# A change to a kernel

A Trainium2 kernel in raw Bass. Each change is traced through the code before it is run; then its result is given, and at the end why.

## The inputs

From the reference program:

~~~python
D_MODEL = 2048
BATCH = 1
SEQ = 256
DEPTH = 2
N_DIFF_HEADS = 4
DIFF_HEAD_DIM = 128
DIFF_V_DIM = 2 * DIFF_HEAD_DIM
N_DIFF_MAPS = 2 * N_DIFF_HEADS
Q_BLOCK = 128
N_RET_HEADS = 4
RET_KEY_DIM = 256
RET_V_DIM = 256
RET_CHUNK = 128
ROPE_BASE = 10000.0
NUM_BUCKETS = 32
MAX_DISTANCE = 128
POOL_WINDOWS = (2, 4, 8, 16)
N_POOL_GROUPS = 4
POOL_GROUP_DIM = D_MODEL // N_POOL_GROUPS
D_FF = 5632
CONV_WIDTH = 3
EPS = 1e-6
NEG_INF = -1e30
DIFF_QK_WIDTH = N_DIFF_HEADS * 2 * DIFF_HEAD_DIM
DIFF_V_WIDTH = N_DIFF_HEADS * DIFF_V_DIM
RET_QK_WIDTH = N_RET_HEADS * RET_KEY_DIM
RET_V_WIDTH = N_RET_HEADS * RET_V_DIM
IN_SPLITS = (DIFF_QK_WIDTH, DIFF_QK_WIDTH, DIFF_V_WIDTH,
             RET_QK_WIDTH, RET_QK_WIDTH, RET_V_WIDTH, RET_V_WIDTH)
IN_WIDTH = sum(IN_SPLITS)
MIX_WIDTH = DIFF_V_WIDTH + RET_V_WIDTH
N_PAR_LAYERS = (DEPTH + 1) // 2
N_POOL_LAYERS = DEPTH // 2
kernel_name = "hybrid_diffattn_retention_pool_convffn"
_drawn_inputs = setup_inputs
def setup_inputs(seed: int = 0) -> dict:
    key = jax.random.key(seed)
    ks = jax.random.split(key, 20)
    f32 = jnp.float32
    nrm = lambda k, shape, s: jax.random.normal(k, shape, f32) * s
    return {
        "x": nrm(ks[0], (BATCH, SEQ, D_MODEL), 1.0),
        "rel_bias": nrm(ks[1], (NUM_BUCKETS, N_DIFF_MAPS), 0.5),
        "mix_norm": 1.0 + nrm(ks[2], (DEPTH, D_MODEL), 0.02),
        "ffn_norm": 1.0 + nrm(ks[3], (DEPTH, D_MODEL), 0.02),
        "final_norm": 1.0 + nrm(ks[4], (D_MODEL,), 0.02),
        "w_in": nrm(ks[5], (N_PAR_LAYERS, D_MODEL, IN_WIDTH), D_MODEL ** -0.5),
        "w_out": nrm(ks[6], (N_PAR_LAYERS, MIX_WIDTH, D_MODEL), MIX_WIDTH ** -0.5),
        "lam_q1": nrm(ks[7], (N_PAR_LAYERS, DIFF_HEAD_DIM), 0.1),
        "lam_k1": nrm(ks[8], (N_PAR_LAYERS, DIFF_HEAD_DIM), 0.1),
        "lam_q2": nrm(ks[9], (N_PAR_LAYERS, DIFF_HEAD_DIM), 0.1),
        "lam_k2": nrm(ks[10], (N_PAR_LAYERS, DIFF_HEAD_DIM), 0.1),
        "diff_subln": 1.0 + nrm(ks[11], (N_PAR_LAYERS, DIFF_V_DIM), 0.02),
        "pool_w": nrm(ks[12], (N_POOL_LAYERS, N_POOL_GROUPS, POOL_GROUP_DIM, POOL_GROUP_DIM), POOL_GROUP_DIM ** -0.5),
        "pool_scale": 1.0 + nrm(ks[13], (N_POOL_LAYERS, D_MODEL), 0.02),
        "w_up": nrm(ks[14], (DEPTH, D_MODEL, 2 * D_FF), D_MODEL ** -0.5),
        "conv_w": nrm(ks[15], (DEPTH, CONV_WIDTH, 2 * D_FF), CONV_WIDTH ** -0.5),
        "conv_b": nrm(ks[16], (DEPTH, 2 * D_FF), 0.01),
        "w_down": nrm(ks[17], (DEPTH, D_FF, D_MODEL), D_FF ** -0.5),
    }
def setup_inputs(seed=0):
    import zlib
    import numpy as np
    out = dict(_drawn_inputs(seed))
    spreads = {}
    factors = {'ffn_norm': 3.319,
     'final_norm': 2.865,
     'lam_k1': 3.146,
     'lam_q2': 3.07,
     'diff_subln': 5.341,
     'pool_scale': 4.934,
     'conv_b': 6.905}
    for name, (base, spread) in spreads.items():
        noise = np.random.default_rng([zlib.crc32(name.encode()), seed]).standard_normal(out[name].shape)
        drawn = base * np.exp(spread * noise) if base else spread * noise
        out[name] = __import__('jax').numpy.asarray(drawn.astype(out[name].dtype))
    for name, factor in factors.items():
        out[name] = (out[name] * factor).astype(out[name].dtype)
    return out
~~~

## The kernel

This version passes the check below. Parts that the changes do not touch are left out, as marked.

~~~python
import math
from contextlib import ExitStack
import concourse.bass as bass
from concourse import mybir
ALU = mybir.AluOpType
ACT = mybir.ActivationFunctionType
AX = mybir.AxisListType
F32 = mybir.dt.float32
F32R = mybir.dt.float32r
P = 128
EPS = 1e-6
LAM_INIT = 0.8 - 0.6 * math.exp(-0.3 * 0)
POOL_WINDOWS = (2, 4, 8, 16)
RAW_SLOTS = 4
KT = 4
def trunk_kernel(nc, xT, rel_bias, norm_g, w_in, w_out, lam, subln, pool_w, pool_scale,
                 w_up, conv, w_down, bucket_onehot, rot_cos, rot_sin, decay, pool_matrix, ident_in, flip_in, outT):
    D, S = xT.shape
    DT = D // P
    DEPTH = w_up.shape[0]
    FF = w_down.shape[1]
    FT = FF // P
    COLS = KT * P
    PAIRS = FF // COLS
    DN_UNITS = FF // COLS
    DN_GROUPS = D // COLS
    UP_UNITS = D // COLS
    BD = rel_bias.shape[1]
# ... lines 29 to 37 left out
    ACCS = [(G, 2 * half, 4 * G + 2 * half, 2) for G, (_, kind) in enumerate(GROUPS) if kind == "f" for half in range(2)]
    ACCS += [(G, 0, 4 * G, 4) for G, (_, kind) in enumerate(GROUPS) if kind != "f"]
    ACCS.sort()
    ACC_AT = {a[2]: i for i, a in enumerate(ACCS)}
# ... lines 42 to 46 left out
    U_UP = [U_OUT + 16, 0]
    U_DN = [U_UP[0] + 8 * PAIRS, 0]
    U_POOL = U_DN[0] + DN_UNITS * DN_GROUPS
    U_UP[1] = U_POOL + 4
    U_DN[1] = U_UP[1] + 8 * PAIRS
    G_OUT = ACC_OUT[-1]
    G_UP = [G_OUT + 4, 0]
    G_DN = [G_UP[0] + 2 * PAIRS, 0]
    G_POOL = G_DN[0] + DN_GROUPS
    G_UP[1] = G_POOL + 4
    G_DN[1] = G_UP[1] + 2 * PAIRS
# ... lines 58 to 68 left out
    SQ_ADDS = [5, 5, 7, 5, 4]
    SQ_BASE = [sum(SQ_ADDS[:n]) for n in range(6)]
# ... lines 71 to 75 left out
    TURN = 32
    NEAR = [P + w for w in POOL_WINDOWS]
    ctx = ExitStack()
    with ctx:
        mixer = ExitStack()
        def sb(name, shape, dt=F32, stack=ctx):
            return stack.enter_context(nc.sbuf_tensor(name, shape, dt))
# ... lines 83 to 85 left out
        hi = sb("hi", [P, KT, COLS], F32R)
        lo = sb("lo", [P, KT, COLS], F32R)
        sqacc = sb("sqacc", [P, 4, S])
        sqt = sb("sqt", [P, 4, S])
        rstd = sb("rstd", [P, S + 2])
        rms = sb("rms", [P, S + 2])
        gains = sb("gains", [P, 5, DT])
# ... lines 93 to 95 left out
        ones = sb("ones", [P, P])
        eps = sb("eps", [P, 1])
        spare = sb("spare", [P, 1])
        ident = sb("ident", [P, P])
        with mixer:
# ... lines 101 to 103 left out
            bias = sb("bias", [P, BD, S], stack=mixer)
# ... lines 105 to 127 left out
        gate = bias
        CONSTS = [(relb[0:NB, :], rel_bias), (onehot[:, :], bucket_onehot), (lamv[:, :], lam),
                  (ident[:, :], ident_in), (flip[:, :], flip_in), (sub[:, :], subln)]
# ... lines 131 to 136 left out
        yv = sb("yv", [P, 4, S])
        yg = sb("yg", [P, 4, S])
        z_of = [t.rearrange("p (t k) s -> p t (k s)", t=2) for t in (yv, yg, u, yv)]
        ps = ctx.enter_context(nc.psum_tensor("ps", [P, 8, 512], F32))
        def sem(name):
            return ctx.enter_context(nc.semaphore(name))
# ... lines 143 to 147 left out
        table_in = sem("table_in")
        raw_full = [sem(f"raw_full{i}") for i in range(RAW_SLOTS)]
        hi_done = sem("hi_done")
        lo_done = sem("lo_done")
        w_used = sem("w_used")
        evacuated = sem("evacuated")
        h_hi = sem("h_hi")
# ... lines 155 to 162 stand in the diff
        setup = sem("setup")
        strip_mm = sem("strip_mm")
        strip_sb = sem("strip_sb")
        strip_out = sem("strip_out")
        bias_in = sem("bias_in")
        sqo_folded = sem("sqo_folded")
        lam_prod = sem("lam_prod")
# ... lines 170 to 197 left out
        x_half = sem("x_half")
# ... lines 199 to 209 left out
        quad_in = [sem(f"quad_in{i}") for i in range(4)]
        y0 = sem("y0")
        y1 = sem("y1")
        y2 = sem("y2")
        silu_done = sem("silu_done")
        gated = sem("gated")
        act_hi = sem("act_hi")
# ... lines 217 to 232 stand in the diff
        turned_v = yv[:, :, :].rearrange("p q e -> p (q e)")
# ... lines 234 to 239 stand in the diff
        def acc_banks(i):
            return ps[:, 2 * (i % 2):2 * (i % 2) + 2, :]
        def by_block(view):
            return view.rearrange("p t (b s) -> p t b s", b=2)
        def mirrored(view):
            return by_block(view)[:, :, :, ::-1]
        def acc_out(i):
            G, t, _, _ = ACCS[i]
            return gate[:, 4 * (G - 12) + t:4 * (G - 12) + t + 2, :]
        def wide_bank(G):
            return 4 - 4 * (G % 2)
# ... lines 251 to 256 left out
        def _(sp):
            def unit(view, k0, cols, u, slot, first):
                if first is not None:
                    sp.wait_ge(lo_done, first)
                sp.dma_start(raw[:, slot], view[:, k0:k0 + KT, cols]).then_inc(raw_full[slot], 16)
            def tiles(w):
                return w.rearrange("(k p) f -> p k f", p=P)
            def free_at(u, j):
                return KT * (u + (min(j - 2, 0) if j < RAW_SLOTS else j - 3))
            def move_quads(n):
                for k, G in enumerate(QUAD_GROUPS):
                    if n == 4 * G + 8:
                        sp.wait_ge(rows_turned, k + 1)
                        for b in range(4):
                            for q in range(4):
                                sp.dma_start(quads_u[q * TURN:(q + 1) * TURN, b * S:(b + 1) * S],
                                             turned_u[b * TURN:(b + 1) * TURN, q * S:(q + 1) * S]).then_inc(quad_there[b], 16)
            win = tiles(w_in[0])
            for n in range(U_OUT):
                c, kind = GROUPS[n // 4]
                move_quads(n)
                if kind == "f":
                    c += HALF * (n % 4 // 2)
                    sp.wait_ge(lo_done, KT * (n - 3))
# ... lines 281 to 283 left out
                if n == 9:
                    for dst, src in TABLES:
                        sp.dma_start(dst, src).then_inc(table_in, 16)
                if n < 2:
                    for kt in range(KT):
                        t = 4 * n + kt
                        if t:
                            sp.dma_start(x[:, t], tiles(xT)[:, t]).then_inc(x_piece(n, kt), 16)
                        sp.dma_start(raw[:, n, kt], win[:, t, c:c + COLS]).then_inc(w_piece(n, kt), 16)
                        if not t:
                            sp.dma_start(x[:, t], tiles(xT)[:, t]).then_inc(x_piece(n, kt), 16)
                    continue
                if n < 4:
                    sp.dma_start(x[:, 4 * n:4 * n + 4], tiles(xT)[:, 4 * n:4 * n + 4]).then_inc(x_in[n], 16)
                unit(win, 4 * (n % 4), slice(c, c + COLS), n, n % 4, KT * (n - 3) if n >= 4 else None)
                if n == 4:
                    for dst, src in CONSTS:
                        sp.dma_start(dst, src).then_inc(c_in, 16)
            wout = tiles(w_out[0])
            for n in range(16):
                g = n // 4
                if n in (8, 12):
                    sp.wait_ge(m_turned, n // 4 - 1)
                    for b in range(4):
                        for q in range(4):
                            sp.dma_start(quads_m[q * TURN:(q + 1) * TURN, b * S:(b + 1) * S],
                                         turned_m[b * TURN:(b + 1) * TURN, q * S:(q + 1) * S]).then_inc(m_in[b], 16)
                move_quads(U_OUT + n)
                unit(wout, 4 * (n % 4), slice(g * COLS, (g + 1) * COLS), U_OUT + n, n % 4, KT * (U_OUT + n - 3))
            for l in range(DEPTH):
                if l == 1:
                    for g in range(4):
                        unit(tiles(pool_w[0, g]), 0, slice(0, COLS), U_POOL + g, g, free_at(U_POOL, g))
                wup, wdn = tiles(w_up[l]), tiles(w_down[l])
                def up_units(i):
                    for gt in range(2):
                        for j in range(UP_UNITS):
                            n = U_UP[l] + 4 * gt + j
                            unit(wup, KT * j, bass.ds(i * COLS + gt * FF, COLS), n, j, i * (8 * KT) + KT * (n - 3))
                up_units(0)
                sp.wait_ge(evacuated, G_UP[l] + 1)
                for b in range(4):
                    for q in range(4):
                        sp.dma_start(quads_v[q * TURN:(q + 1) * TURN, b * S:(b + 1) * S],
# ... lines 328 to 347 stand in the diff
                for kt in range(KT):
                    pe.wait_ge(lo_done, base + KT * n + kt + 1)
                    if ready is not None:
                        ready(kt)
                    mv = moving(kt)
                    def wide(m):
                        pe.matmul(ps[:, bank + m, :], hi[:, kt, m * P:(m + 1) * P], mv, start=first and kt == 0,
                                  stop=False, skip_group_check=True)
                    def narrow(m):
                        return pe.matmul(ps[:, bank + m, S:2 * S], lo[:, kt, m * P:(m + 1) * P], mv[:, 0:S],
                                         start=False, stop=last and kt == KT - 1, skip_group_check=True)
                    if in_rows is None or kt in in_rows:
                        for row in (0, 2):
                            wide(row)
                            wide(row + 1)
                            narrow(row)
                            mm = narrow(row + 1)
                    else:
                        for m in range(4):
                            wide(m)
                            mm = narrow(m)
# ... lines 369 to 425 stand in the diff
                    for a in range(2):
                        mv = h[:, 8 * j + 2 * kt + a, :]
                        for m in range(2):
                            c = slice(a * HALF + m * P, a * HALF + (m + 1) * P)
                            pe.matmul(acc[:, m, :], hi[:, kt, c], mv, start=first and kt == 0 and a == 0, stop=False,
                                      skip_group_check=True)
                        for m in range(2):
                            c = slice(a * HALF + m * P, a * HALF + (m + 1) * P)
                            mm = pe.matmul(acc[:, m, S:2 * S], lo[:, kt, c], mv[:, 0:S], start=False,
                                           stop=last and kt == KT - 1 and a == 1, skip_group_check=True)
                    mm.then_inc(w_used, 1)
            def narrow_unit(n, acc, first, last):
                for kt in range(KT):
                    t = KT * n + kt
                    xh, xl = h[:, t, 0:S], h[:, t, S:2 * S]
                    pe.wait_ge(lo_done, t + 1)
                    pe.wait_ge(h_hi, t + 1)
                    for m in range(4):
                        c, out = slice(m * P, (m + 1) * P), acc[:, m // 2, (m % 2) * S:(m % 2 + 1) * S]
                        pe.matmul(out, hi[:, kt, c], xh, start=first and kt == 0 and m % 2 == 0, stop=False,
                                  skip_group_check=True)
                        pe.matmul(out, lo[:, kt, c], xh, start=False, stop=False, skip_group_check=True)
                    pe.wait_ge(h_lo, t + 1)
                    for m in range(4):
                        c, out = slice(m * P, (m + 1) * P), acc[:, m // 2, (m % 2) * S:(m % 2 + 1) * S]
                        mm = pe.matmul(out, hi[:, kt, c], xl, start=False, stop=last and kt == KT - 1,
                                       skip_group_check=True)
                    mm.then_inc(w_used, 1)
            def token_unit(n, acc, first, last, j, ready=None, src=h, base=0):
                for kt in range(KT):
                    pe.wait_ge(lo_done, base + KT * n + kt + 1)
                    if ready is not None:
                        ready(kt)
                    for t in range(2):
                        xh = src[:, KT * j + kt, t * P:(t + 1) * P]
                        xl = src[:, KT * j + kt, S + t * P:S + (t + 1) * P]
                        pe.matmul(acc[:, t, :], xh, hi[:, kt, :], start=first and kt == 0, stop=False,
                                  skip_group_check=True)
                        pe.matmul(acc[:, t, :], xh, lo[:, kt, :], start=False, stop=False, skip_group_check=True)
                        mm = pe.matmul(acc[:, t, :], xl, hi[:, kt, :], start=False, stop=last and kt == KT - 1,
                                       skip_group_check=True)
                    mm.then_inc(w_used, 1)
            def sum_squares(n, bank):
                pe.wait_ge(sq_added, SQ_BASE[n + 1])
                if n != 2:
                    mm = pe.matmul(ps[:, bank, 0:S], ones[:, :], sqacc[:, 0, :], start=True, stop=True,
                                   skip_group_check=True)
                if n in (0, 2):
                    for t in range(2):
                        mm = pe.matmul(ps[:, bank, S + t:S + t + 1], sqacc[:, 0, t * P:(t + 1) * P], ones[:, 0:1],
                                       start=n == 2 and t == 0, stop=True, skip_group_check=True)
                mm.then_inc(norm_sum, 1)
            def scores(a):
# ... lines 479 to 486 left out
                for m in range(2):
                    t = 2 * (a % 2) + m
                    pe.matmul(ps[:, 4 + m, 0:S], q[:, t, P:2 * P], k[:, t, :], start=True, stop=True,
                              skip_group_check=True)
                    mm = pe.matmul(ps[:, 4 + m, S:S + P], q[:, t, 0:P], k[:, t, 0:P], start=False, stop=True,
                                   skip_group_check=True)
                mm.then_inc(score_mm, 1)
            def turn(a):
# ... lines 495 to 497 left out
                for c in range(3):
                    mm = pe.matmul(ps[:, 6, c * P:(c + 1) * P], am[:, c * P:(c + 1) * P], flip[:, :], start=c == 0,
                                   stop=True, skip_group_check=True)
                mm.then_inc(turned, 1)
            def attend(a):
# ... lines 503 to 507 left out
                for t in range(2):
                    c = slice((a % 2) * HEAD_V + t * P, (a % 2) * HEAD_V + (t + 1) * P)
                    o = ps[:, 7, t * S:(t + 1) * S]
                    pe.matmul(o[:, 0:P], v[:, 0, c], amT[:, 2 * P:3 * P], start=t == 0, stop=True,
                              skip_group_check=True)
                    pe.matmul(o[:, P:2 * P], v[:, 0, c], amT[:, 0:P], start=False, stop=False, skip_group_check=True)
                    mm = pe.matmul(o[:, P:2 * P], v[:, 1, c], amT[:, P:2 * P], start=False, stop=True,
                                   skip_group_check=True)
                mm.then_inc(head_mm, 1)
            def head_squares(n):
# ... lines 518 to 522 left out
                pe.matmul(ps[:, 6, 0:S], ones[:, :], sqo[:, 0, :], start=True, stop=True,
                          skip_group_check=True).then_inc(ssq_mm, 1)
            def ret_scores(r):
# ... lines 526 to 531 left out
                for t in range(2):
                    i = 2 * (r % 2) + t
                    pe.matmul(ps[:, 4, 0:S], k[:, i, 0:P], q[:, i, :], start=t == 0, stop=t == 1,
                              skip_group_check=True)
                    mm = pe.matmul(ps[:, 4, S:S + P], k[:, i, P:2 * P], q[:, i, P:2 * P], start=False, stop=t == 1,
                                   skip_group_check=True)
                mm.then_inc(rscore_mm, 1)
            def retain(r):
# ... lines 540 to 543 left out
                for t in range(2):
# ... lines 545 to 547 left out
                    mm = pe.matmul(o[:, P:2 * P], v[:, 1, c], sc[:, 0, S:S + P], start=False, stop=True,
                                   skip_group_check=True)
# ... lines 550 to 556 left out
            for n in range(U_OUT):
                G, j = divmod(n, 4)
# ... lines 559 to 589 left out
            for g in range(4):
                G = G_OUT + g
                pe.wait_ge(evacuated, G - 1)
# ... lines 593 to 604 left out
            for l in range(DEPTH):
                if l == 1:
                    def pool_tokens(g):
# ... lines 608 to 611 left out
                        for m in range(4):
                            c = slice(m * P, (m + 1) * P)
                            out = ps[:, b + m // 2, (m % 2) * S:(m % 2 + 1) * S]
                            pe.matmul(out[:, 0:NEAR[g]], z[:, 0, c], pool_m[:, g, 0:NEAR[g]], start=m % 2 == 0, stop=False,
                                      skip_group_check=True)
                            mm = pe.matmul(out[:, P:2 * P], z[:, 1, c], pool_m[:, g, S:S + P], start=False, stop=True,
                                           skip_group_check=True)
                        mm.then_inc(pooled_mm, 1)
# ... lines 620 to 634 left out
                def up(i, first):
                    for gt in range(2):
                        G = G_UP[l] + gt
                        pe.wait_ge(evacuated, i * 2 + G - (2 if first and gt == 0 and l == 1 else 1))
                        for j in range(UP_UNITS):
                            def split(kt):
                                pe.wait_ge(h_lo, H_BASE[2 * l + 1] + KT * j + kt + 1)
                            token_unit(U_UP[l] + 4 * gt + j, ps[:, wide_bank(G):wide_bank(G) + 2, :], j == 0,
# ... lines 643 to 645 left out
                            if first and gt == 1 and j == 0:
                                sum_squares(2 * l + 1, wide_bank(G_UP[l]) + 3)
                up(0, True)
                pe.wait_ge(rms_done, 2 * l + 2)
                with pe.Fori(1, PAIRS) as i:
                    up(i, False)
                for g in range(DN_GROUPS):
                    G = G_DN[l] + g
                    pe.wait_ge(evacuated, G - 1)
# ... lines 655 to 667 stand in the diff
            def w_hi(n, base, slot, uses, between=None):
                sc_e.wait_ge(raw_full[slot], uses)
                for kt in range(KT):
                    if n:
                        sc_e.wait_ge(w_used, base + KT * (n - 1) + kt + 1)
                    a_.activation(hi[:, kt, :], raw[:, slot, kt, :], ACT.Copy).then_inc(hi_done, 1)
                    if between is not None:
                        between(kt)
            def h_one(g, m, gain):
                t = g * 4 + m
                a_.activation(h[:, t, 0:S], x[:, t, :], ACT.Copy, scale=gains[:, gain, t:t + 1]).then_inc(h_hi, 1)
# ... lines 679 to 693 left out
            def square(n, g):
                if g >= 2:
                    sc_e.wait_ge(sq_added, SQ_BASE[n] + g - 1)
# ... lines 697 to 699 left out
                a_.activation(dst[:, :, :], x[:, 4 * g:4 * g + 4, :], ACT.Square).then_inc(sq_ready, 1)
            def root(n, bank):
                sc_e.wait_ge(norm_sum, n + 1)
                w = NORM_COLS[n]
                a_.activation(rms[:, w], ps[:, bank, w], ACT.Sqrt, scale=1.0 / D, bias=eps[:, :]).then_inc(rms_done, 1)
            def exps(a):
                sc_e.wait_ge(negmaxed, a + 1)
                for b, cols in enumerate((slice(0, S), slice(S, S + P))):
                    for m in range(2):
                        i = 2 * b + m
                        a_.activation(sc[:, m, cols], sc[:, m, cols], ACT.Exp, bias=negmx[:, i:i + 1],
                                      accum_out=den[:, i:i + 1]).then_inc(exped, 1)
            def keep_turned(a):
# ... lines 713 to 715 left out
                a_.activation(amT[:, :], ps[:, 6, 0:384], ACT.Copy).then_inc(turned_sb, 1)
            def keep_head(n):
# ... lines 718 to 721 left out
                a_.activation(heads[:, 2 * i:2 * i + 2, :], ps[:, 7, :].rearrange("p (t s) -> p t s", t=2),
                              ACT.Copy).then_inc(head_kept, 1)
                if n:
                    sc_e.wait_ge(ssq_mm, n)
                a_.activation(sqo[:, :, :], ps[:, 7, :].rearrange("p (t s) -> p t s", t=2),
                              ACT.Square).then_inc(head_kept, 1)
            def head_root(lo_h, hi_h):
                sc_e.wait_ge(ssq_kept, hi_h)
                c = slice(lo_h % 4, lo_h % 4 + hi_h - lo_h)
                a_.activation(ssq[:, c, :], ssq[:, c, :], ACT.Sqrt, scale=1.0 / HEAD_V, bias=eps[:, :]).then_inc(head_rms, 1)
# ... lines 732 to 866 left out
            for l in range(DEPTH):
                if l == 1:
                    def project_out(g, ts=range(2)):
# ... lines 870 to 872 left out
                        for t in ts:
                            a_.activation(z_of[g][:, t, :], ps[:, POOL_BANKS[g] + t, :], ACT.Copy,
                                          scale=rstd[:, S + t:S + t + 1]).then_inc(z_ready, 1)
# ... lines 876 to 953 left out
                for j in range(DN_UNITS):
# ... lines 955 to 959 left out
                    w_hi(U_DN[l] + j, 0, j % 4, 16 * (R_DN[l][j % 4] + j // 4 + 1), spread)
                    if j == 0:
                        rows_away(G_DN[l] - 1)
# ... lines 963 to 966 left out
                def weigh(kt, g):
                    t = 4 * g - 4 + kt
                    sc_e.wait_ge(sq_ready, 4 * 4 + g)
                    a_.activation(x[:, t, :], x[:, t, :], ACT.Copy, scale=gains[:, 4, t:t + 1]).then_inc(weighted, 1)
                for g in range(1, DN_GROUPS):
                    for j in range(DN_UNITS):
# ... lines 973 to 976 left out
                        if j == 7 and l == 0 and g == 3:
                            a_.activation(spare[:, :], eps[:, :], ACT.Sqrt)
                        if j == 6 and l == 1:
                            between = lambda kt: weigh(kt, g)
                        w_hi(U_DN[l] + j, g * (DN_UNITS * KT), s, (g * DN_USES[s] + (R_DN[l][s] + j // 4 + 1)) * 16,
                             between)
                        if j == 5:
# ... lines 984 to 1009 stand in the diff
                for kt in kts:
                    ve.wait_ge(hi_done, base + KT * n + kt + 1)
                    ve.tensor_tensor(lo[:, kt, :], raw[:, slot, kt, :], hi[:, kt, :].bitcast(F32),
                                     ALU.subtract).then_inc(lo_done, 1)
                    if between is not None:
                        between(kt)
            def add_squares(n, g):
                ve.wait_ge(sq_ready, 4 * n + g + 1)
                if g > 1:
                    ve.wait_ge(sq_added, SQ_BASE[n] + g - 1)
                ve.tensor_tensor(sqacc[:, :, :], sqacc[:, :, :], sqt[:, :, :], ALU.add).then_inc(sq_added, 1)
            def fold_squares(n):
                ve.wait_ge(sq_added, SQ_BASE[n] + SQ_GROUPS[n] - 1)
                ve.tensor_tensor(sqacc[:, 0:2, :], sqacc[:, 0:2, :], sqacc[:, 2:4, :], ALU.add).then_inc(sq_added, 1)
                ve.wait_ge(sq_added, SQ_BASE[n] + SQ_GROUPS[n])
                ve.tensor_tensor(sqacc[:, 0, :], sqacc[:, 0, :], sqacc[:, 1, :], ALU.add).then_inc(sq_added, 1)
            def fold_last(step):
                if step == 0:
                    ve.wait_ge(sq_ready, 4 * 3)
                    ve.tensor_tensor(sqt[:, 0:2, :], sqt[:, 0:2, :], sqt[:, 2:4, :], ALU.add).then_inc(sq_added, 1)
                if step == 1:
                    ve.wait_ge(sq_added, SQ_BASE[3] - 2)
                    ve.tensor_tensor(sqt[:, 0, :], sqt[:, 0, :], sqt[:, 1, :], ALU.add).then_inc(sq_added, 1)
                if step == 2:
                    ve.wait_ge(sq_added, SQ_BASE[3] - 1)
                    ve.tensor_tensor(sqacc[:, 0, :], sqacc[:, 0, :], sqt[:, 0, :], ALU.add).then_inc(sq_added, 1)
            def h_lo_group(n, g, gain, ms=range(4)):
                for m in ms:
                    t = 4 * g + m
                    ve.wait_ge(h_hi, H_BASE[n] + t + 1)
                    ve.scalar_tensor_tensor(h[:, t, S:2 * S], x[:, t, :], gains[:, gain, t:t + 1],
                                            h[:, t, 0:S].bitcast(F32), ALU.mult, ALU.subtract).then_inc(h_lo, 1)
# ... lines 1042 to 1052 left out
            def take_out(i):
                G, t, n, units = ACCS[i]
                acc = acc_banks(i)
                kind = GROUPS[G][1]
                if kind == "t":
                    ve.wait_ge(w_used, KT * (n + units))
# ... lines 1059 to 1067 left out
                ve.tensor_tensor(dst, dst, acc[:, :, S:2 * S], ALU.add).then_inc(half_sum, 1)
                ve.wait_ge(half_sum, halves)
                ve.tensor_tensor(dst, dst, rstd_2, ALU.mult).then_inc(evacuated, 1)
            def turn_rows(G):
                ve.wait_ge(w_used, KT * (4 * G + 4))
                rows = acc_banks(ACC_AT[4 * G]).rearrange("p t (m q f) -> p q (t m) f", m=4, q=4)
# ... lines 1074 to 1368 left out
            def add_down(l, g):
                ve.wait_ge(w_used, KT * (U_DN[l] + DN_UNITS * (g + 1)))
                b, xs = wide_bank(G_DN[l] + g), x[:, 4 * g:4 * g + 4, :]
# ... lines 1372 to 1374 left out
            for l in range(DEPTH):
                if l == 1:
                    def pool_out(g):
                        ve.wait_ge(pooled_mm, g + 1)
                        b = POOL_BANKS[g]
                        for m in range(4):
                            t = 4 * g + m
                            last = ve.scalar_tensor_tensor(x[:, t, :], ps[:, b + m // 2, (m % 2) * S:(m % 2 + 1) * S],
# ... lines 1383 to 1452 left out
                for j in range(DN_UNITS):
                    w_lo(U_DN[l] + j, 0, j % 4)
                    if j == 0:
                        turn_up(KT * U_DN[l], G_DN[l] - 1)
# ... lines 1457 to 1469 left out
                for g in range(1, DN_GROUPS):
                    for j in range(DN_UNITS):
                        between = None
                        if 1 <= j <= 4:
                            between = lambda kt: turn_down(l, g - 1, 4 * (j - 1) + kt)
                        if j == 7 and l == 0:
                            between = lambda kt: h_lo_group(2, g - 1, 2, [kt])
                        w_lo(U_DN[l] + DN_UNITS * g + j, 0, j % 4, between=between)
                        if j == 4:
                            add_turned(l, g - 1)
                        if j == 8 and g > 1:
# ... lines 1481 to 1508 stand in the diff
            rot_n = [0]
            def rotate(buf, i):
                t1, t2 = buf[:, 2 * i, :], buf[:, 2 * i + 1, :]
                def mark(ins):
                    ins.then_inc(rotA, 1)
                    rot_n[0] += 1
                if rot_n[0]:
                    pool_e.wait_ge(rotated, rot_n[0])
                g_.tensor_tensor(rot[:, 0, :], t1, cos[:, :], ALU.mult)
                g_.tensor_tensor(rot[:, 1, :], t2, sin[:, :], ALU.mult)
                g_.tensor_tensor(rot[:, 2, :], t1, sin[:, :], ALU.mult)
                mark(g_.tensor_tensor(t2, t2, cos[:, :], ALU.mult))
                pool_e.wait_ge(rotA, rot_n[0])
                g_.tensor_tensor(t1, rot[:, 0, :], rot[:, 1, :], ALU.subtract)
                g_.tensor_tensor(t2, rot[:, 2, :], t2, ALU.add).then_inc(rotated, 1)
            pool_e.wait_ge(table_in, 16 * N_TABLE)
            for part in range(2):
                pool_e.wait_ge(evacuated, 10 + 5 * part + 2)
                rotate(qb[part], 0)
                rotate(qb[part], 1)
# ... lines 1529 to 1540 stand in the diff
    dist = 255 - np.arange(span)
    d = np.maximum(dist, 0)
    large = 16 + (np.log(np.maximum(d, 1).astype(np.float32) / np.float32(16)) / np.float32(math.log(max_dist / 16))
                  * np.float32(nb - 16)).astype(np.int32)
    bucket = np.where(d < 16, d, np.minimum(large, nb - 1))
    onehot = np.zeros((nb + 1, span), np.float32)
    onehot[bucket[dist >= 0], np.nonzero(dist >= 0)[0]] = 1.0
    onehot[nb, dist < 0] = -1e30
# ... lines 1549 to 1556 left out
    return {
# ... lines 1558 to 1562 left out
        "ident": np.eye(128, dtype=np.float32),
# ... lines 1564 to 1570 left out
    S = a["x"].shape[1]
# ... lines 1572 to 1607 left out
~~~

## The check

Each version is built for the chip and then run in the instruction-level simulator with its race detector on. The run must end, and the outputs must be finite and agree with the reference within bounds. A version can fail by a data race, a semaphore race, a deadlock, NaN or inf, wrong values, a read of memory that it has not written, or a refusal by the build. The simulator fills memory that was never written with NaN and refuses most reads of bytes that still belong to an earlier tile.

## Change 1, to the kernel above

~~~diff
--- before.py
+++ after.py
@@ -155,8 +155,6 @@
         h_lo = sem("h_lo")
         sq_ready = sem("sq_ready")
         sq_added = sem("sq_added")
-        sq_folded = sem("sq_folded")
-        early_added = sem("early_added")
         norm_sum = sem("norm_sum")
         rms_done = sem("rms_done")
         rstd_ready = sem("rstd_ready")
@@ -217,16 +215,23 @@
         act_lo = sem("act_lo")
         z_ready = sem("z_ready")
         pooled_mm = sem("pooled_mm")
-        last_added = sem("last_added")
         weighted = sem("weighted")
-        out_pool = sem("out_pool")
+        x_rows = sem("x_rows")
+        x_there = [sem(f"x_there{i}") for i in range(4)]
         tail_mm = sem("tail_mm")
-        mean_mm = sem("mean_mm")
+        base_mm = sem("base_mm")
+        base_ready = sem("base_ready")
+        rows_added = sem("rows_added")
+        rows_squared = sem("rows_squared")
         token_rms = sem("token_rms")
         token_rstd = sem("token_rstd")
         rstd_mm = sem("rstd_mm")
         rstd_copied = sem("rstd_copied")
+        scaler = sem("scaler")
+        columns_mm = sem("columns_mm")
+        columns_out = sem("columns_out")
         out_ready = sem("out_ready")
+        out_pool = sem("out_pool")
         out_done = sem("out_done")
         turned_u = sqt[:, :, :].rearrange("p q e -> p (q e)")
         quads_u = sqacc[:, :, :].rearrange("p q e -> p (q e)")
@@ -234,6 +239,13 @@
         quads_v = yg[:, :, :].rearrange("p q e -> p (q e)")
         turned_m = qb[0][:, :, :].rearrange("p q e -> p (q e)")
         quads_m = qb[1][:, :, :].rearrange("p q e -> p (q e)")
+        x_turned_rows = yv[:, :, :].rearrange("p q e -> p (q e)")
+        x_tok = x[:, 12:16, :].rearrange("p q e -> p (q e)")
+        y_tok = u[:, :, :].rearrange("p (t k) s -> p t (k s)", t=2)
+        LAST_BANK = 4 - 4 * ((G_DN[1] + 3) % 2)
+        token = [slice(t * P, (t + 1) * P) for t in range(2)]
+        RSTD_BANKS = ((5 - LAST_BANK, 3 + LAST_BANK),
+                      (2 + LAST_BANK, 4 - LAST_BANK))
         rstd_b = rstd[:, 0:S]
         rstd_2 = rstd_b.unsqueeze(1).to_broadcast([P, 2, S])
         rstd_4 = rstd_b.unsqueeze(1).to_broadcast([P, 4, S])
@@ -328,20 +340,41 @@
                                      turned_v[b * TURN:(b + 1) * TURN, q * S:(q + 1) * S]).then_inc(v_there[b], 16)
                 with sp.Fori(1, PAIRS) as i:
                     up_units(i)
-                with sp.Fori(0, DN_GROUPS) as g:
+                def down_unit(g, j):
+                    unit(wdn, KT * j, bass.ds(g * COLS, COLS), U_DN[l], j % 4,
+                         g * (DN_UNITS * KT) + free_at(U_DN[l], j))
+                if l == 1:
+                    for g in range(2):
+                        for j in range(DN_UNITS):
+                            down_unit(g, j)
+                            if g == 1 and j == 4:
+                                sp.wait_ge(x_rows, 1)
+                                for b in range(4):
+                                    for q in range(4):
+                                        sp.dma_start(x_tok[b * TURN:(b + 1) * TURN, q * S:(q + 1) * S],
+                                                     x_turned_rows[q * TURN:(q + 1) * TURN, b * S:(b + 1) * S]
+                                                     ).then_inc(x_there[b], 16)
+                with sp.Fori(2 * l, DN_GROUPS) as g:
                     for j in range(DN_UNITS):
-                        unit(wdn, KT * j, bass.ds(g * COLS, COLS), U_DN[l], j % 4,
-                             g * (DN_UNITS * KT) + free_at(U_DN[l], j))
+                        down_unit(g, j)
             out_k = outT.rearrange("(k p) s -> p k s", p=P)
-            sp.wait_ge(out_ready, 1)
-            sp.dma_start(out_k[:, 4:6], x[:, 4:6]).then_inc(out_done, 16)
-            sp.wait_ge(out_ready, 3)
-            sp.dma_start(out_k[:, 8:12], x[:, 8:12]).then_inc(out_done, 16)
-            sp.wait_ge(out_pool, 1)
-            sp.dma_start(out_k[:, 0:4], x[:, 0:4]).then_inc(out_done, 16)
-            sp.wait_ge(out_ready, 5)
-            sp.dma_start(out_k[:, 14:16], x[:, 14:16]).then_inc(out_done, 16)
-            sp.wait_ge(out_done, 16 * 6)
+            def rows_out_of(t, g):
+                src = yg[:, :, token[t]] if g == 3 else x[:, 4 * g:4 * g + 4, token[t]]
+                sp.dma_start(out_k[:, 4 * g:4 * g + 4, token[t]], src).then_inc(out_done, 16)
+            for t in range(2):
+                sp.wait_ge(out_ready, 2 * t + 1)
+                rows_out_of(t, 0)
+                if t:
+                    sp.wait_ge(columns_out, 8)
+                    rows_out_of(1, 3)
+                sp.wait_ge(out_ready, 2 * t + 2)
+                rows_out_of(t, 1)
+                sp.wait_ge(out_pool, t + 1)
+                rows_out_of(t, 2)
+                if not t:
+                    sp.wait_ge(columns_out, 4)
+                    rows_out_of(0, 3)
+            sp.wait_ge(out_done, 16 * 8)
         @block.tensor
         def _(pe):
             def wide_unit(n, base, bank, first, last, moving, ready=None, in_rows=None):
@@ -369,57 +402,34 @@
                     mm.then_inc(w_used, 1)
             def opening(j):
                 return (0, 3) if j == 0 else ()
-            def last_unit(n, bank, spare_bank):
-                def moving(kt):
-                    return act[:, KT * (DN_UNITS - 1) + kt, :]
-                def wide(kt, m):
-                    pe.matmul(ps[:, bank + m, :], hi[:, kt, m * P:(m + 1) * P], moving(kt), start=False, stop=False,
-                              skip_group_check=True)
-                def narrow(kt, m, stop):
-                    return pe.matmul(ps[:, bank + m, S:2 * S], lo[:, kt, m * P:(m + 1) * P], moving(kt)[:, 0:S],
-                                     start=False, stop=stop, skip_group_check=True)
-                def folded(kt):
-                    out, c = ps[:, spare_bank, 0:S], slice(3 * P, 4 * P)
-                    pe.matmul(out, hi[:, kt, c], moving(kt)[:, 0:S], start=kt == 0, stop=False, skip_group_check=True)
-                    pe.matmul(out, hi[:, kt, c], moving(kt)[:, S:2 * S], start=False, stop=False, skip_group_check=True)
-                    return pe.matmul(out, lo[:, kt, c], moving(kt)[:, 0:S], start=False, stop=kt == KT - 1,
-                                     skip_group_check=True)
-                pe.wait_ge(lo_done, KT * n + 1)
-                wide(0, 0)
-                wide(0, 1)
-                narrow(0, 0, False)
-                narrow(0, 1, False)
-                wide(0, 2)
-                narrow(0, 2, False)
+            def last_unit(n, acc, bank):
+                pe.wait_ge(sq_added, SQ_BASE[5])
                 pe.wait_ge(evacuated, G_DN[1] + 3)
-                folded(0)
-                pe.wait_ge(lo_done, KT * (n + 1))
-                for m in range(3):
-                    wide(1, m)
-                    wide(2, m)
-                    narrow(1, m, False)
-                    narrow(2, m, False)
-                    wide(3, m)
-                    narrow(3, m, True).then_inc(tail_mm, 1)
-                for kt in range(1, KT):
-                    mm = folded(kt)
-                mm.then_inc(tail_mm, 1)
-            def final_mean(bank):
-                pe.wait_ge(sq_folded, 1)
-                for i in range(4):
-                    if i:
-                        pe.wait_ge(sq_ready, 4 * 4 + 4 + i)
-                    part = sqt[:, i, :] if i else sqacc[:, 0, :]
-                    for t in range(2):
-                        mm = pe.matmul(ps[:, bank, t:t + 1], part[:, t * P:(t + 1) * P], ones[:, 0:1],
-                                       start=i == 0 and t == 0, stop=i == 3, skip_group_check=True)
-                mm.then_inc(mean_mm, 1)
-                pe.wait_ge(token_rstd, 1)
-                for copy in range(2):
-                    for t in range(2):
-                        mm = pe.matmul(ps[:, bank + 1 + copy, t * P:(t + 1) * P], rms[:, 2 + t:3 + t].to_broadcast([P, P]),
-                                       ident[:, :], start=t == 0, stop=True, skip_group_check=True)
-                    mm.then_inc(rstd_mm, 1)
+                for t in range(2):
+                    mm = pe.matmul(ps[:, bank, t:t + 1], sqacc[:, 0, token[t]], ones[:, 0:1], start=t == 0, stop=True,
+                                   skip_group_check=True)
+                mm.then_inc(base_mm, 1)
+                for t in range(2):
+                    for kt in range(KT):
+                        if not t:
+                            pe.wait_ge(lo_done, KT * n + kt + 1)
+                        k = KT * (DN_UNITS - 1) + kt
+                        xh, xl = act[:, k, t * P:(t + 1) * P], act[:, k, S + t * P:S + (t + 1) * P]
+                        pe.matmul(acc[:, t, :], xh, hi[:, kt, :], start=False, stop=False, skip_group_check=True)
+                        pe.matmul(acc[:, t, :], xh, lo[:, kt, :], start=False, stop=False, skip_group_check=True)
+                        mm = pe.matmul(acc[:, t, :], xl, hi[:, kt, :], start=False, stop=kt == KT - 1, skip_group_check=True)
+                    mm.then_inc(tail_mm, 1)
+            def last_norm(bank, spare_banks):
+                for t in range(2):
+                    pe.wait_ge(token_rstd, t + 1)
+                    for b in spare_banks[t]:
+                        pe.matmul(ps[:, b, 0:P], rms[:, 2 + t:3 + t].to_broadcast([P, P]), ident[:, :], start=True,
+                                  stop=True, skip_group_check=True).then_inc(rstd_mm, 1)
+                    pe.wait_ge(scaler, t + 1)
+                    for m in range(4):
+                        mm = pe.matmul(ps[:, bank + t, m * P:(m + 1) * P], y_tok[:, t, m * P:(m + 1) * P], yv[:, t, 0:P],
+                                       start=m == 0, stop=True, skip_group_check=True)
+                    mm.then_inc(columns_mm, 1)
             def half_unit(n, acc, first, last, j):
                 for kt in range(KT):
                     pe.wait_ge(lo_done, KT * n + kt + 1)
@@ -655,13 +665,13 @@
                     for j in range(DN_UNITS):
                         n, whole = U_DN[l] + DN_UNITS * g + j, j == DN_UNITS - 1
                         pe.wait_ge(act_lo, l * PAIRS + j + 1)
-                        if g < DN_GROUPS - 1:
+                        if l == 1 and g == DN_GROUPS - 1 and whole:
+                            last_unit(n, ps[:, wide_bank(G):wide_bank(G) + 2, :], wide_bank(G + 1))
+                        elif l == 1 or g < DN_GROUPS - 1:
                             token_unit(n, ps[:, wide_bank(G):wide_bank(G) + 2, :], j == 0, whole, j, None, act)
-                        elif l == 0 or not whole:
+                        else:
                             wide_unit(n, 0, wide_bank(G), j == 0, whole, lambda kt: act[:, KT * j + kt, :], None, opening(j))
-                        else:
-                            last_unit(n, wide_bank(G_DN[1] + 3), wide_bank(G_DN[1] + 4) + 3)
-            final_mean(wide_bank(G_DN[1] + 4))
+            last_norm(wide_bank(G_DN[1] + 4) + 2, RSTD_BANKS)
         @block.scalar
         def _(sc_e):
             a_ = nc.scalar
@@ -984,26 +994,29 @@
                             sc_e.wait_ge(evacuated, g + G_DN[l])
                             square(2 * l + 2, g - 1)
             a_.activation(spare[:, :], eps[:, :], ACT.Sqrt)
-            sc_e.wait_ge(sq_added, SQ_BASE[4] + 2)
-            for m in range(4):
-                t = 12 + m
-                sc_e.wait_ge(last_added, m + 1)
-                a_.activation(sqt[:, m, :], x[:, t, :], ACT.Square).then_inc(sq_ready, 1)
-                if m:
-                    sc_e.wait_ge(sq_ready, 4 * 4 + 3 + m)
-                    a_.activation(x[:, t - 1, :], x[:, t - 1, :], ACT.Copy, scale=gains[:, 4, t - 1:t]).then_inc(weighted, 1)
-            sc_e.wait_ge(mean_mm, 1)
-            a_.activation(rms[:, 0:2], ps[:, wide_bank(G_DN[1] + 4), 0:2], ACT.Sqrt, scale=1.0 / D,
-                          bias=eps[:, :]).then_inc(token_rms, 1)
-            sc_e.wait_ge(sq_ready, 4 * 4 + 3 + 4)
-            a_.activation(x[:, 15, :], x[:, 15, :], ACT.Copy, scale=gains[:, 4, 15:16]).then_inc(weighted, 1)
-            sc_e.wait_ge(rstd_mm, 2)
-            a_.activation(rstd_b, ps[:, wide_bank(G_DN[1] + 4) + 2, 0:S], ACT.Copy).then_inc(rstd_copied, 1)
-            out_k = outT.rearrange("(k p) s -> p k s", p=P)
-            sc_e.wait_ge(out_ready, 2)
-            sc_e.dma_start(out_k[:, 6:8], x[:, 6:8]).then_inc(out_done, 16)
-            sc_e.wait_ge(out_ready, 4)
-            sc_e.dma_start(out_k[:, 12:14], x[:, 12:14]).then_inc(out_done, 16)
+            def token_root(t):
+                sc_e.wait_ge(rows_added, t + 1)
+                a_.activation(sqt[:, 2 * t:2 * t + 2, :].rearrange("p k s -> p (k s)"), y_tok[:, t, :], ACT.Square,
+                              accum_out=rms[:, 6 + t:7 + t]).then_inc(rows_squared, 1)
+                sc_e.wait_ge(rows_squared, t + 1)
+                sc_e.wait_ge(base_ready, 1)
+                a_.activation(rms[:, t:t + 1], rms[:, 6 + t:7 + t], ACT.Sqrt, scale=1.0 / D,
+                              bias=rms[:, 4 + t:5 + t]).then_inc(token_rms, 1)
+            def copy_rstd(t):
+                sc_e.wait_ge(rstd_mm, 2 * t + 2)
+                bank = RSTD_BANKS[t][1]
+                a_.activation(rstd[:, token[t]], ps[:, bank, 0:P], ACT.Copy).then_inc(rstd_copied, 1)
+            def weigh_columns(t):
+                sc_e.wait_ge(columns_mm, t + 1)
+                for m in range(4):
+                    a_.activation(yg[:, m, token[t]], ps[:, wide_bank(G_DN[1] + 4) + 2 + t, m * P:(m + 1) * P], ACT.Copy,
+                                  scale=gains[:, 4, 12 + m:13 + m]).then_inc(columns_out, 1)
+            token_root(0)
+            copy_rstd(0)
+            token_root(1)
+            weigh_columns(0)
+            copy_rstd(1)
+            weigh_columns(1)
         @block.vector
         def _(ve):
             def w_lo(n, base, slot, kts=range(KT), between=None):
@@ -1481,28 +1494,39 @@
                             add_squares(2 * l + 2, g - 1)
                         if j == 9 and g == 3:
                             fold_squares(2 * l + 2)
-            xs, b = x[:, 15, :], wide_bank(G_DN[1] + 3) + 3
-            ve.wait_ge(w_used, KT * (U_DN[1] + DN_UNITS * DN_GROUPS - 1))
-            ve.tensor_tensor(xs, ps[:, b, 0:S], xs, ALU.add).then_inc(early_added, 1)
-            ve.wait_ge(early_added, 1)
-            ve.tensor_tensor(xs, ps[:, b, S:2 * S], xs, ALU.add).then_inc(early_added, 1)
-            for m in range(3):
-                b, xs = wide_bank(G_DN[1] + 3) + m, x[:, 12 + m, :]
-                ve.wait_ge(tail_mm, m + 1)
-                ve.tensor_tensor(xs, ps[:, b, 0:S], xs, ALU.add).then_inc(x_half, 1)
-                ve.wait_ge(x_half, 3 + m + 1)
-                ve.tensor_tensor(xs, ps[:, b, S:2 * S], xs, ALU.add).then_inc(last_added, 1)
-            ve.wait_ge(tail_mm, 4)
-            ve.wait_ge(early_added, 2)
-            ve.tensor_tensor(x[:, 15, :], ps[:, wide_bank(G_DN[1] + 4) + 3, 0:S], x[:, 15, :], ALU.add).then_inc(last_added, 1)
-            ve.wait_ge(token_rms, 1)
-            ve.reciprocal(rms[:, 2:4], rms[:, 0:2]).then_inc(token_rstd, 1)
-            rstd_ps = ps[:, wide_bank(G_DN[1] + 4) + 1, 0:S]
-            ve.wait_ge(rstd_mm, 1)
-            ve.wait_ge(weighted, DT)
-            for t, many in ((4, 2), (6, 2), (8, 4), (12, 2), (14, 2)):
-                ve.tensor_tensor(x[:, t:t + many, :], rstd_ps.unsqueeze(1).to_broadcast([P, many, S]),
-                                 x[:, t:t + many, :], ALU.mult).then_inc(out_ready, 1)
+                        if l == 1 and g == 1 and j == 0:
+                            ve.transpose(x_turned_rows.rearrange("p (b k c) -> p b k c", b=4, k=8),
+                                         x[:, 12:16, :].rearrange("p m (t b s) -> p b (m t) s", t=2, b=4)).then_inc(x_rows, 1)
+            def add_rows(t):
+                ve.wait_ge(tail_mm, t + 1)
+                rows = ps[:, wide_bank(G_DN[1] + 3) + t, :].rearrange("p (m q c) -> p q m c", m=4, q=4)
+                old = x_tok.rearrange("p (q m t c) -> p t q m c", q=4, m=4, t=2)[:, t]
+                ve.tensor_tensor(y_tok[:, t, :].rearrange("p (m q c) -> p q m c", m=4, q=4), rows, old,
+                                 ALU.add).then_inc(rows_added, 1)
+            def token_inverse(t):
+                ve.wait_ge(token_rms, t + 1)
+                ve.reciprocal(rms[:, 2 + t:3 + t], rms[:, t:t + 1]).then_inc(token_rstd, 1)
+                ve.wait_ge(token_rstd, t + 1)
+                ve.tensor_scalar(yv[:, t, 0:P], ident[:, :], rms[:, 2 + t:3 + t], None, ALU.mult).then_inc(scaler, 1)
+            def scale_columns(t, g):
+                ve.wait_ge(rstd_mm, 2 * t + 1)
+                ve.wait_ge(weighted, 12)
+                bank = RSTD_BANKS[t][0]
+                xs = x[:, 4 * g:4 * g + 4, token[t]]
+                ve.tensor_tensor(xs, ps[:, bank, 0:P].unsqueeze(1).to_broadcast([P, 4, P]), xs, ALU.mult).then_inc(out_ready, 1)
+            ve.wait_ge(base_mm, 1)
+            ve.tensor_scalar(rms[:, 4:6], ps[:, wide_bank(G_DN[1] + 4), 0:2], 1.0 / D, EPS, ALU.mult, ALU.add
+                             ).then_inc(base_ready, 1)
+            for b in range(4):
+                ve.wait_ge(x_there[b], 64)
+            add_rows(0)
+            token_inverse(0)
+            add_rows(1)
+            scale_columns(0, 0)
+            scale_columns(0, 1)
+            token_inverse(1)
+            scale_columns(1, 0)
+            scale_columns(1, 1)
         @block.gpsimd
         def _(pool_e):
             g_ = nc.gpsimd
@@ -1529,12 +1553,11 @@
                 pool_e.wait_ge(evacuated, 10 + 5 * part + 4)
                 rotate(kb[part], 0)
                 rotate(kb[part], 1)
-            pool_e.wait_ge(sq_added, SQ_BASE[5])
-            pool_e.wait_ge(sq_ready, 4 * 4 + 4)
-            g_.tensor_tensor(sqacc[:, 0, :], sqacc[:, 0, :], sqt[:, 0, :], ALU.add).then_inc(sq_folded, 1)
-            pool_e.wait_ge(weighted, 4)
-            pool_e.wait_ge(rstd_copied, 1)
-            g_.tensor_tensor(x[:, 0:4, :], x[:, 0:4, :], rstd_4, ALU.mult).then_inc(out_pool, 1)
+            pool_e.wait_ge(weighted, 12)
+            for t in range(2):
+                pool_e.wait_ge(rstd_copied, t + 1)
+                g_.tensor_tensor(x[:, 8:12, token[t]], x[:, 8:12, token[t]],
+                                 rstd[:, token[t]].unsqueeze(1).to_broadcast([P, 4, P]), ALU.mult).then_inc(out_pool, 1)
 def _constants(S):
     import numpy as np
     nb, max_dist, span = 32, 128, 384
~~~

### Trace

1. Hunks in order.
- Semaphores: drops `sq_folded`, `early_added`, `last_added`, `mean_mm`; adds twelve, net +8.
- Views: `x_turned_rows` on `yv`, `x_tok` on `x[:, 12:16]`, `y_tok` on `u`; `LAST_BANK`, `token`, `RSTD_BANKS`.
- SP: layer 1 down groups 0 and 1 unrolled, 16 DMAs `yv` to `x_tok`, `Fori(2 * l, 4)`, eight output DMAs.
- PE: new `last_unit` and `last_norm`.
- PE loop: layer 1 group 3 becomes `token_unit`.
- ACT: `token_root`, `copy_rstd`, `weigh_columns`; writes `sqt`, `rms`, `rstd`, `yg`.
- DVE: one `ve.transpose`, `add_rows`, `token_inverse`, `scale_columns`.
- POOL: scales `x[:, 8:12]` per token half.

2. Banks. `ACC_OUT`, which gives `G_OUT`, is left out, so take L = `LAST_BANK` (0 or 4) and O = 4 − L. The accumulator is L, L+1; the base sum is O; columns are O+2, O+3. `RSTD_BANKS` is (O+1, L+3) and (L+2, O). All lie in 0..7. The Trainium skill (PSUM — Partial Sum Buffer) states that two engines in one bank and quadrant collide, even two readers. DVE reads O, L, L+1, O+1, L+2. ACT reads L+3, O+2, O, O+3. Only O is shared.

3. Can uses of O overlap? The first PE write follows `pe.wait_ge(evacuated, G_DN[1] + 3)`, which frees group 2's O and O+1. DVE reads O after `base_mm` 1 and raises `base_ready`. ACT waits `base_ready` before its Sqrt; `token_rms` 2 gates `token_rstd` 2, which gates PE's second write of O. ACT reads it at `rstd_mm` 4. The four uses form one chain.

4. Other readers: `tail_mm` 1 and 2 guard L and L+1, `rstd_mm` 1, 2, 3 guard O+1, L+3, L+2, `columns_mm` 1 and 2 guard O+2, O+3. Each increment is on the last matmul into that bank, and the same page states that matmuls complete in program order. Written-bits: `start=t == 0` clears O only, and column 1 overwrites on clear bits. L and L+1 were opened by `token_unit` at j = 0 and are not cleared again. `start=m == 0` opens each column bank.

5. Layout. VectorE transposes 32×32 blocks. Input element: partition 32q+c, tile m, token 128t+32b+s. It lands in `yv` at partition 32q+s, position (b, (m t), c). DMA (b, q) copies partitions 32q.., columns 256b.. to partitions 32b.., columns 256q... So `x_tok[32b+s]` holds (q m t c), exactly `"p (q m t c) -> p t q m c"`. PSUM column 128m+32q+c is read as `(m q c)`, the same feature. The merge `(m t)` has strides 256 and 128 with t = 2, so it is one step of 128. The add has one PSUM input and three free dims.

6. Overwriting `x[:, 12:16]`. The DMAs follow `sp.wait_ge(x_rows, 1)`, so the transpose has finished reading. `weigh` touches t = 4g−4+kt, at most 11; `square` takes groups 0..2. DVE waits each `x_there[b]` for 64 = 4 × 16, the full count. `token_inverse` writes `yv[:, t, 0:P]` only after those waits, so the DMA reads of `yv` are over.

7. Is `yv` free at g = 1, j = 0? `w_lo` there waits `hi_done`, which follows `w_used` of group 0's unit 10, which PE ran after `act_lo` 22. The last gating pass is therefore done. The scratch buffer of `turn_down` and `add_turned` is left out. For `u` and `yg`, the new writes follow `tail_mm`, itself behind `evacuated` at `G_DN[1] + 3`.

8. SP counts. `down_unit` has the old arguments: g = 0, j = 0 waits `lo_done` 4(U−2); g = 1, j = 4 waits 44 + 4(U+1); g = 3, j = 10 waits 132 + 4(U+7). Groups 0, 1 unrolled plus `Fori(2, 4)` give 44 units. Can `x_rows` block the stream? The transpose needs only unit (1, 0), issued four units before the wait. No cycle arises.

9. Squares. `SQ_BASE` = 0, 5, 10, 17, 22, 26. Layer 1 adds two `add_squares` (g = 2, 3 at j = 8) and two folds at g = 3, j = 9: 22 + 4 = 26. The folds sit before `w_lo` of unit 10 and need nothing from `last_unit`, so `pe.wait_ge(sq_added, SQ_BASE[5])` is met. `last_unit` raises no `w_used`; the old one did not either, and `w_hi` of unit 10 waits only on unit 9's count.

10. Removed waits. ACT lost `sq_added >= SQ_BASE[4] + 2` before writing `sqt`. It is replaced by `sq_added` 26 → `tail_mm` → `rows_added` → Square. POOL's fold is gone with its reader. `early_added`, `last_added` and the tail's `x_half` wait leave together with their producers.

11. Statistics. `rms[:, 4:6]` = base/D + EPS is written by DVE and read after `base_ready`. `rms[:, 6 + t]` comes from `accum_out` and is read after `rows_squared` t+1. Sqrt gives sqrt(tail/D + base/D + EPS). The reciprocal follows `token_rms`; the `tensor_scalar` that uses it as a pointer scalar follows `ve.wait_ge(token_rstd, t + 1)`. The Trainium skill (VectorE: DVE Perf Modes) warns that such a same-engine read is stale without a semaphore; this line supplies it. Columns 0..7 of `rms` are each written before they are read.

12. Values. The broadcast matmul gives out[m, n] = rstd[n]. `y_tok` transposed times diag(rstd) gives feature-major y·rstd, after `scaler` t+1, and `weigh_columns` applies `gains[:, 4, 12 + m]`. Tiles 0..11 are squared first (`sq_ready` 16+g), weighted, then scaled once: DVE groups 0, 1, POOL group 2. POOL reads only SBUF (`x`, `rstd`), after `weighted` 12 and `rstd_copied`. `weighted` reaches 3 × 4 = 12. The dtype of `u` is left out; `z_of` already feeds it to PE as a stationary operand.

13. Tail order. DVE `add_rows(0)` → ACT `token_root(0)` → DVE `token_inverse(0)` → PE t = 0 → ACT `copy_rstd(0)`. `token_root(1)` needs `rows_added` 2, which DVE issues right after `token_inverse(0)`. `scale_columns(0, *)` needs `rstd_mm` 1 and `weighted` 12; `token_inverse(1)` then releases PE t = 1. Every wait has an earlier producer.

14. Outputs. `out_ready` 1..4 are (t, g) = (0,0), (0,1), (1,0), (1,1), matching waits 2t+1 and 2t+2. `columns_out` 4 and 8, `out_pool` 1 and 2 match their halves. Eight DMAs cover 4 groups × 2 halves, and the final wait is 128.

15. Weighing. The printed lines show no fault in banks, counts, layout or values. The riskiest new access is the reuse of `yv` by the transpose, then the DMAs, then the diagonal: `sp.wait_ge(x_rows, 1)` and `ve.wait_ge(x_there[b], 64)` close it among the printed users, while `turn_down`'s scratch stays unseen. The forecast is a pass.

Verdict before the run: it passes the check (chance of passing: 74 in 100).

### Result

The version passed the check. It also gave the right result on a Trainium2 chip.

## Why change 1 passed

A near version failed with a data race:

~~~text
PsumBankConflict: PSUM bank conflict (core 0): DVE READ(ps) and the earlier Activation READ(ps) both use PSUM bank 5, partitions 0-31, and nothing orders them: the earlier instruction is Activation instruction #1968 and engine DVE is only synchronized with Activation instructions through #1967.
Prior Instruction I-9919 : ACT Activation wait:S[rstd_mm]>=1 out=[dt.float32@rstd_set:[[258, 128], [1, 128]]] in=[dt.float32@ps_set+2560:[[4096, 128], [1, 128]], 0, 1, 0] func=ActivationFunctionType.Copy  update:S[rstd_copied]++1
[cut]
~~~

From that version to this one:

~~~diff
--- before.py
+++ after.py
@@ -243,5 +243,8 @@
         x_tok = x[:, 12:16, :].rearrange("p q e -> p (q e)")
         y_tok = u[:, :, :].rearrange("p (t k) s -> p t (k s)", t=2)
+        LAST_BANK = 4 - 4 * ((G_DN[1] + 3) % 2)
         token = [slice(t * P, (t + 1) * P) for t in range(2)]
+        RSTD_BANKS = ((5 - LAST_BANK, 3 + LAST_BANK),
+                      (2 + LAST_BANK, 4 - LAST_BANK))
         rstd_b = rstd[:, 0:S]
         rstd_2 = rstd_b.unsqueeze(1).to_broadcast([P, 2, S])
@@ -420,6 +423,7 @@
                 for t in range(2):
                     pe.wait_ge(token_rstd, t + 1)
-                    pe.matmul(ps[:, spare_banks[t], 0:P], rms[:, 2 + t:3 + t].to_broadcast([P, P]), ident[:, :], start=True,
-                              stop=True, skip_group_check=True).then_inc(rstd_mm, 1)
+                    for b in spare_banks[t]:
+                        pe.matmul(ps[:, b, 0:P], rms[:, 2 + t:3 + t].to_broadcast([P, P]), ident[:, :], start=True,
+                                  stop=True, skip_group_check=True).then_inc(rstd_mm, 1)
                     pe.wait_ge(scaler, t + 1)
                     for m in range(4):
@@ -668,5 +672,5 @@
                         else:
                             wide_unit(n, 0, wide_bank(G), j == 0, whole, lambda kt: act[:, KT * j + kt, :], None, opening(j))
-            last_norm(wide_bank(G_DN[1] + 4) + 2, (wide_bank(G_DN[1] + 4) + 1, wide_bank(G_DN[1] + 3) + 2))
+            last_norm(wide_bank(G_DN[1] + 4) + 2, RSTD_BANKS)
         @block.scalar
         def _(sc_e):
@@ -1000,6 +1004,6 @@
                               bias=rms[:, 4 + t:5 + t]).then_inc(token_rms, 1)
             def copy_rstd(t):
-                sc_e.wait_ge(rstd_mm, t + 1)
-                bank = (wide_bank(G_DN[1] + 4) + 1, wide_bank(G_DN[1] + 3) + 2)[t]
+                sc_e.wait_ge(rstd_mm, 2 * t + 2)
+                bank = RSTD_BANKS[t][1]
                 a_.activation(rstd[:, token[t]], ps[:, bank, 0:P], ACT.Copy).then_inc(rstd_copied, 1)
             def weigh_columns(t):
@@ -1506,7 +1510,7 @@
                 ve.tensor_scalar(yv[:, t, 0:P], ident[:, :], rms[:, 2 + t:3 + t], None, ALU.mult).then_inc(scaler, 1)
             def scale_columns(t, g):
-                ve.wait_ge(rstd_mm, t + 1)
+                ve.wait_ge(rstd_mm, 2 * t + 1)
                 ve.wait_ge(weighted, 12)
-                bank = (wide_bank(G_DN[1] + 4) + 1, wide_bank(G_DN[1] + 3) + 2)[t]
+                bank = RSTD_BANKS[t][0]
                 xs = x[:, 4 * g:4 * g + 4, token[t]]
                 ve.tensor_tensor(xs, ps[:, bank, 0:P].unsqueeze(1).to_broadcast([P, 4, P]), xs, ALU.mult).then_inc(out_ready, 1)
~~~

The weakest place is the broadcast inverse RMS in PSUM, which two engines need at once: DVE in `scale_columns`, and ACT in `copy_rstd`, which copies it to SBUF for POOL. The Trainium skill (PSUM — Partial Sum Buffer) states that two engines on one bank and quadrant collide, two readers included.

In the near version one matmul per token half wrote one bank, and both readers took `(wide_bank(G_DN[1] + 4) + 1, wide_bank(G_DN[1] + 3) + 2)[t]` after the same wait, `rstd_mm` at `t + 1`. Nothing ordered them. The message shows ACT's Copy, I-9919, waiting `rstd_mm` >= 1 and reading bank 5 (offset 2560 = 5 × 512); the unordered DVE read is likely `scale_columns(0, 0)`. Message and skill page agree.

Here `for b in spare_banks[t]` writes the broadcast twice. Bank 5 at t = 0 implies `LAST_BANK` = 0, so `RSTD_BANKS` = ((5, 3), (2, 4)): DVE reads 5 and 2 at `rstd_mm` 1 and 3, ACT reads 3 and 4 at 2 and 4. Bank 4 also held the base sum that DVE read. The chain `base_ready`, `token_rms`, `token_rstd` 2, PE's write, `rstd_mm` 4 orders ACT's read behind it.

The trace in hindsight. Step 2 decided it: it listed each engine's tail banks under the two-readers rule and found one shared bank, which step 3 closed. Step 4 matched `rstd_mm` 1, 2, 3 to their banks.

Steps 7 and 12 rested on left-out lines: the scratch of `turn_down` and `add_turned`, the dtype of `u`. Step 2 covered both values of `LAST_BANK` that the left-out `ACC_OUT` allows. Step 9's two `add_squares` stand in print, as `if j == 8 and g > 1:` and the first context line of the hunk that follows it; 22 + 4 = 26 recounts. The near version's bank 5 fixes L = 0, O = 4. The run settles that the reuse of `yv`, `u` and `yg` raised no race, and that `u` builds as a stationary operand.

To carry over. When a change gives one PSUM result to both ScalarE and VectorE, list the bank each engine reads: a common wait on the matmul does not order the two readers, so if both read one bank and quadrant, give each its own bank or put an order between them, such as a semaphore chain.
